# A change to a kernel

A Trainium2 kernel in Tile for eight cores. Each change is traced through the code before it is run; then its result is given, and at the end why.

## The inputs

From the reference program:

~~~python
D_MODEL = 1024
BATCH = 1
SEQ = 1024
DEPTH = 1
PLE_DIM = 256
NSA_HEADS = 8
NSA_GROUPS = 2
NSA_HPG = NSA_HEADS // NSA_GROUPS
HEAD_DIM = 64
CMP_LEN = 32
CMP_STRIDE = 16
CMP_HIDDEN = 256
SEL_LEN = 64
SEL_TOP = 16
WINDOW = 512
Q_BLOCK = 128
FORCE_SCORE = 1e4
CONV_CH = 512
CONV_WIDTH = 31
D_FF = 2816
FFN_CONV_WIDTH = 3
EPS = 1e-6
NEG = -1e30
NSA_Q = NSA_HEADS * HEAD_DIM
NSA_KV = 3 * 2 * NSA_GROUPS * HEAD_DIM
NSA_GATE = 3 * NSA_HEADS
CONV_IN = 2 * CONV_CH
MERGE = 2 * D_MODEL
N_IN = NSA_Q + NSA_KV + NSA_GATE + CONV_IN + MERGE
IN_SPLITS = (NSA_Q, NSA_Q + NSA_KV, NSA_Q + NSA_KV + NSA_GATE, NSA_Q + NSA_KV + NSA_GATE + CONV_IN)
kernel_name = "hybrid_nsa_conformer_convffn_ple"
~~~

## The kernel

This version passes the check below. Parts that the changes do not touch are left out, as marked.

~~~python
from concourse import mybir
import concourse.bass as bass
import contextlib
BF = mybir.dt.bfloat16
F32 = mybir.dt.float32
ALU = mybir.AluOpType
AF = mybir.ActivationFunctionType
AX = mybir.AxisListType
NEG = -1e30
EPS = 1e-6
G = [list(range(8))]
ALL = ("core_a", "core_b", "hbm")
KB = 1024
OFF = {
    "wzm": 0, "u2a": 0, "fa": 0, "wpg": 16 * KB, "won": 32 * KB, "wco": 40 * KB, "wout": 48 * KB, "wup": 64 * KB,
    "wpl": 75 * KB, "wdn": 79 * KB,
    "uT": 79 * KB, "w1k": 95 * KB, "w1v": 103 * KB, "wA": 111 * KB, "rawk": 120 * KB + 512, "rawv": 122 * KB + 512, "th": 124 * KB + 512,
    "xt": 127 * KB, "pts": 127 * KB, "ptw": 143 * KB, "xs0": 143 * KB, "xs1": 145 * KB, "junk": 147 * KB, "ptc": 153 * KB,
    "qa0": 155 * KB, "qa1": 157 * KB, "qa2": 159 * KB, "ka_s": 161 * KB, "ka_w": 163 * KB,
    "h1": 127 * KB, "h2": 131 * KB, "ct00": 135 * KB, "ct01": 137 * KB, "ct10": 139 * KB, "ct11": 141 * KB,
    "ge0": 143 * KB, "ge1": 145 * KB, "hs0": 147 * KB, "hs1": 149 * KB, "vb0": 151 * KB, "vb1": 153 * KB + 64,
    "hr0": 155 * KB + 128, "hr1": 157 * KB + 128, "hr2": 159 * KB + 128, "gth": 161 * KB + 128, "fin": 163 * KB + 128,
# ... lines 23 to 25 left out
}
def input_shard_spec():
    return {
        "p": (None, None, ALL, None),
        "conv_w": (None, None, ALL),
        "conv_b": (None, ALL),
    }
def kernel(tc, ins, outs):
    nc = tc.nc
    V, S, P, T = nc.vector, nc.scalar, nc.gpsimd, nc.tensor
    pid = nc.partition_id()
    grp = pid // 4
    st = contextlib.ExitStack()
    with st:
        cst = st.enter_context(tc.sbuf_pool(name="cst", bufs=1))
        mm = st.enter_context(tc.sbuf_pool(name="mm", bufs=1))
        def at(name, shape, dtype=BF):
            return mm.tile(shape, dtype, name=name, offset=OFF[name])
        def load(out, in_):
            nc.sync.dma_start(out=out, in_=in_)
        def rows(ap):
            return ap[(slice(None),) * len(ap.shape)].flatten().rearrange("(k p) -> k p", p=128)
        def wview(key):
            return ins[key][0].rearrange("(k p) n -> p k n", p=128)
        def exchange(out, in_, **kw):
            with tc.collective(replica_groups=G, shared_outs=[out], sems=1) as cc:
                (recv,) = cc.sems
                inc = cc.remote_dma_broadcast_einops(out, in_, remote_sem=recv, **kw)
                cc.wait_inc(recv, inc, acquire=[out])
        w_in = wview("w_in")
        gm = cst.tile([8, 128], BF, name="gm")
        load(gm[:], rows(ins["g_mix"]))
        xt = at("xt", [128, 8, 1024])
        for t in range(8):
            load(xt[:, t, :], ins["x"][0, t * 128:(t + 1) * 128, :])
        wA = at("wA", [128, 8, 600])
        def kvcol(j):
            return bass.ds(grp * 64 + (512 + j * 128), 64)
        for (o, c, n) in ((0, bass.ds(pid * 64, 64), 64), (64, kvcol(0), 64), (128, kvcol(2), 64), (192, kvcol(1), 64),
                          (256, kvcol(4), 64), (320, bass.ds(pid * 64 + 1304, 64), 64), (384, bass.ds(pid * 64 + 1816, 64), 64),
                          (448, kvcol(3), 64), (512, kvcol(5), 64), (576, slice(1280, 1304), 24)):
            load(wA[:, :, o:o + n], w_in[:, :, c])
        w1, w2 = {}, {}
        for kv in "kv":
# ... lines 70 to 73 left out
            w2[kv] = cst.tile([128, 2, 64], BF, name="w2" + kv)
            load(w2[kv][:], ins[f"w_cmp_{kv}2"][0].rearrange("(m p) n -> p m n", p=128))
        ident = cst.tile([128, 128], BF, name="ident")
        P.memset(ident[:], 0.0)
        P.affine_select(out=ident[:], in_=ident[:], pattern=[[-1, 128]], compare_op=ALU.not_equal, fill=1.0, base=0, channel_multiplier=1)
        mhalf = cst.tile([128, 1], F32, name="mhalf")
        P.memset(mhalf[:], -0.5)
        stg = cst.tile([72, 128], BF, name="stg")
        cw = cst.tile([32, 128], BF, name="cw")
        w4 = cst.tile([4, 2, 352], BF, name="w4")
        pl_ = nc.gpsimd.dma_start
        pl_(out=stg[40:56, :], in_=rows(ins["cmp_pos_k"]))
        pl_(out=stg[56:72, :], in_=rows(ins["cmp_pos_v"]))
        pl_(out=cw[0:31, :].rearrange("p (a b) -> p a b", a=2), in_=ins["conv_w"][0].unsqueeze(1).to_broadcast([31, 2, 64]))
        pl_(out=cw[31:32, :].rearrange("p (a b) -> p a b", a=2), in_=ins["conv_b"][:, :].unsqueeze(1).to_broadcast([1, 2, 64]))
        pl_(out=stg[24:28, :], in_=rows(ins["conv_ln_g"]))
        pl_(out=stg[28:32, :], in_=rows(ins["conv_ln_b"]))
        pl_(out=stg[32:40, :], in_=rows(ins["b_conv_out"]))
        pl_(out=stg[8:16, :], in_=rows(ins["g_ffn"]))
        pl_(out=stg[16:24, :], in_=rows(ins["g_ple"]))
        for gv in range(2):
            sl = bass.ds(pid * 352 + gv * 2816, 352)
            pl_(out=w4[0:3, gv, :], in_=ins["ffn_conv_w"][0, :, sl])
            pl_(out=w4[3:4, gv, :], in_=ins["ffn_conv_b"][:, sl])
        pl_(out=stg[0:8, :], in_=rows(ins["g_mix"]))
        wzm = at("wzm", [128, 8, 2048])
        for k in range(8):
            load(wzm[:, k, :], w_in[:, k, 2328:4376])
        def wtile(key, name, k0, n=1024):
            t = at(name, [128, k0, n])
            for k in range(0, k0, 2):
                load(t[:, k:k + 2, :], wview(key)[:, k:k + 2, :])
            return t
        wco = wtile("w_conv_out", "wco", 4)
        won = wtile("w_o_nsa", "won", 4)
        wout = wtile("w_out", "wout", 8)
        xo = cst.tile([128, 1024], BF, name="xo")
        load(xo[:], ins["x"][0, bass.ds(pid * 128, 128), :])
        pown = cst.tile([128, 256], BF, name="pown")
        load(pown[:], ins["p"][0, 0])
        wpl = wtile("w_ple", "wpl", 2)
        wup = at("wup", [128, 8, 704])
        for gv in range(2):
            for k in (0, 4):
                load(wup[:, k:k + 4, gv * 352:gv * 352 + 352], wview("w_up")[:, k:k + 4, bass.ds(pid * 352 + gv * 2816, 352)])
        mcaus = cst.tile([128, 128], BF, name="mcaus")
        P.memset(mcaus[:], 0.0)
        P.affine_select(out=mcaus[:], in_=mcaus[:], pattern=[[-1, 128]], compare_op=ALU.is_ge, fill=NEG, base=0, channel_multiplier=1)
        mwin = cst.tile([128, 128], BF, name="mwin")
        P.memset(mwin[:], 0.0)
        P.affine_select(out=mwin[:], in_=mwin[:], pattern=[[1, 128]], compare_op=ALU.is_gt, fill=NEG, base=0, channel_multiplier=-1)
        mcmp = cst.tile([128, 8, 63], BF, name="mcmp")
        P.memset(mcmp[:], 0.0)
        P.affine_select(out=mcmp[:], in_=mcmp[:], pattern=[[128, 8], [-16, 63]], compare_op=ALU.is_ge, fill=NEG, base=-31, channel_multiplier=1)
        nident = cst.tile([128, 128], BF, name="nident")
        P.tensor_scalar(out=nident[:], in0=ident[:], scalar1=-1.0, scalar2=None, op0=ALU.mult)
        def rstd_of(dst, src, mul, eps=EPS):
            tmp = cst.tile([128, 1], F32, name="rs_tmp", bufs=4)
            V.tensor_scalar(out=tmp[:], in0=src, scalar1=mul, scalar2=eps, op0=ALU.mult, op1=ALU.add)
            P.tensor_tensor(out=dst, in0=tmp[:], in1=mhalf[:], op=ALU.pow)
        psa = contextlib.ExitStack()
        pa = psa.enter_context(tc.psum_pool(name="pa", bufs=1))
        def bk(name, tag, dt=F32):
            return pa.tile([128, 512 if dt == F32 else 1024], dt, name=name, tag=tag, bufs={"m": 3, "s": 3, "e": 2}[tag])
        gmp = bk("gmp", "e", BF)
        T.transpose(gmp[:, 0:8], gm[:], ident[0:8, 0:8])
        gmT = cst.tile([128, 8], F32, name="gmT")
        V.tensor_copy(gmT[:], gmp[:, 0:8])
        uT = at("uT", [128, 8, 1024])
        ssq = cst.tile([128, 8], F32, name="ssq")
        rstd = cst.tile([128, 8], F32, name="rstd")
        junk = at("junk", [128, 1024])
        xs_ = [at("xs0", [128, 1024]), at("xs1", [128, 1024])]
        for t in range(8):
            S.activation(out=junk[:], in_=xt[:, t, :], func=AF.Square, accum_out=ssq[:, t:t + 1])
            rstd_of(rstd[:, t:t + 1], ssq[:, t:t + 1], 1.0 / 1024)
            xs = xs_[t % 2]
            V.tensor_scalar(out=xs[:], in0=xt[:, t, :], scalar1=rstd[:, t:t + 1], scalar2=None, op0=ALU.mult)
            tp = bk("tp", "s", BF)
            for k in range(8):
                T.transpose(tp[:, k * 128:(k + 1) * 128], xs[:, k * 128:(k + 1) * 128], ident[:])
            V.tensor_copy(uT[:, :, t * 128:(t + 1) * 128], tp[:].rearrange("p (k t) -> p k t", k=8))
        qa = [at(f"qa{b}", [65, 1024]) for b in range(3)]
        ka_s = at("ka_s", [65, 1024])
        ka_w = at("ka_w", [65, 1024])
        ka_c = cst.tile([65, 64], BF, name="ka_c")
        raw = {kv: at("raw" + kv, [128, 1024]) for kv in "kv"}
        th = at("th", [128, 1024])
        cP = cst.tile([128, 528], BF, name="cP")
        va = {b: cst.tile([128, 8, 65], BF, name="va" + b) for b in "sw"}
        vc = cst.tile([63, 65], BF, name="vc")
        P.memset(ka_s[64:65, :], 1.0)
        P.memset(ka_w[64:65, :], 1.0)
        P.memset(ka_c[64:65, :], 1.0)
        P.memset(cP[:, 0:16], 0.0)
        for b in "sw":
            P.memset(va[b][:, :, 64:65], 1.0)
        P.memset(vc[:, 64:65], 1.0)
        scaled = set()
        def scale_w(o, n):
            for k in range(8):
                V.tensor_scalar(out=wA[:, k, o:o + n], in0=wA[:, k, o:o + n], scalar1=gmT[:, k:k + 1], scalar2=None, op0=ALU.mult)
        def proj(col, n, h, p0=0):
            dst = bk("pj", "m")
            for k in range(8):
                T.matmul(dst[p0:p0 + n, :], lhsT=wA[:, k, col:col + n], rhs=uT[:, k, h * 512:(h + 1) * 512], start=(k == 0), stop=(k == 7))
            return dst
        scale_w(0, 256)
        for h in range(2):
            c = slice(h * 512, h * 512 + 512)
            t1 = proj(0, 128, h)
            S.mul(qa[0][0:64, c], t1[0:64, :], 0.125)
            V.tensor_copy(raw["k"][0:64, c], t1[64:128, :])
            if h == 0:
                S.copy(raw["k"][64:128, 0:511], t1[64:128, 1:512])
            else:
                S.copy(raw["k"][64:128, 511:1023], t1[64:128, :])
            t2 = proj(128, 128, h)
            V.tensor_copy(ka_s[0:64, c], t2[0:64, :])
            V.tensor_copy(raw["v"][0:64, c], t2[64:128, :])
            if h == 0:
                S.copy(raw["v"][64:128, 0:511], t2[64:128, 1:512])
            else:
                S.copy(raw["v"][64:128, 511:1023], t2[64:128, :])
        for b in (1, 2):
            P.tensor_copy(qa[b][0:64, :], qa[0][0:64, :])
        scale_w(256, 344)
        t3 = []
        for h in range(2):
            t4 = proj(384, 64, h, p0=64)
            S.activation(out=th[64:128, h * 512:h * 512 + 512], in_=t4[64:128, :], func=AF.Tanh, scale=0.5)
            t3 = proj(256, 128, h)
            V.tensor_copy(ka_w[0:64, h * 512:h * 512 + 512], t3[0:64, :])
            for par in range(2):
                V.scalar_tensor_tensor(out=cP[par * 64:par * 64 + 64, 16 + h * 256:272 + h * 256], in0=th[64:128, h * 512 + par:h * 512 + 512:2],
                                       scalar=1.0, in1=t3[64:128, par::2], op0=ALU.add, op1=ALU.mult)
        ka = {"s": ka_s, "w": ka_w}
        QI = {"c": 0, "s": 1, "w": 2}
        mx = {b: cst.tile([128, 8, 2], F32, name="mx" + b) for b in "csw"}
        for b in "csw":
            P.memset(mx[b][:], NEG)
        pt = {"s": at("pts", [128, 8, 1024]), "w": at("ptw", [128, 8, 640])}
        ptc = at("ptc", [63, 1024])
        def rowmax(b, i):
            sl = slice(i * 128, i * 128 + 128)
            if b == "c":
                sc = bk("sc", "s")
                T.matmul(sc[:, 0:63], lhsT=qa[0][0:64, sl], rhs=ka_c[0:64, 0:63], start=True, stop=False)
                T.matmul(sc[:, 0:63], lhsT=ident[:], rhs=mcmp[:, i, :], start=False, stop=True)
                V.reduce_max(out=mx["c"][:, i, 0:1], in_=sc[:, 0:63], axis=AX.X)
                return
            j0 = max(0, i - 4) if b == "w" else 0
            n = (i + 1 - j0) * 128
            for ci, c0 in enumerate(range(0, n, 512)):
                c1 = min(n, c0 + 512)
                masks = []
                if c1 == n:
                    masks.append((n - 128 - c0, mcaus))
                if b == "w" and i >= 4 and c0 == 0:
                    masks.append((0, mwin))
                sp = bk("sp", "s")
                T.matmul(sp[:, 0:c1 - c0], lhsT=qa[0][0:64, sl], rhs=ka[b][0:64, j0 * 128 + c0:j0 * 128 + c1], start=True, stop=not masks)
                for mi, (o, mk) in enumerate(masks):
                    T.matmul(sp[:, o:o + 128], lhsT=ident[:], rhs=mk[:], start=False, stop=mi == len(masks) - 1)
                V.reduce_max(out=mx[b][:, i, ci:ci + 1], in_=sp[:, 0:c1 - c0], axis=AX.X)
        def maxrow(b, h):
            mb_ = cst.tile([128, 4], BF, name="mb_", bufs=3)
            V.scalar_tensor_tensor(out=mb_[:], in0=mx[b][:, h * 4:h * 4 + 4, 0], scalar=-1e20, in1=mx[b][:, h * 4:h * 4 + 4, 1], op0=ALU.max, op1=ALU.max)
            mp = bk("mp", "e")
            for i in range(4):
                T.matmul(mp[64:65, i * 128:i * 128 + 128], lhsT=mb_[:, i:i + 1], rhs=nident[:], start=True, stop=True)
            S.copy(qa[QI[b]][64:65, h * 512:h * 512 + 512], mp[64:65, :])
        def expT(b, h):
            q = qa[QI[b]]
            if b == "c":
                cp = bk("cp", "e")
                T.matmul(cp[0:63, :], lhsT=ka_c[:, 0:63], rhs=q[:, h * 512:h * 512 + 512], start=True, stop=False)
                for i in range(4):
                    T.matmul(cp[0:63, i * 128:i * 128 + 128], lhsT=mcmp[:, h * 4 + i, :], rhs=ident[:], start=False, stop=i == 3)
                S.activation(out=ptc[:, h * 512:h * 512 + 512], in_=cp[0:63, :], func=AF.Exp)
                return
            for j in range(4 * h + 4):
                q0 = max(j * 128, h * 512)
                q1 = h * 512 + 512
                if b == "w":
                    q1 = min(q1, j * 128 + 640)
                n = q1 - q0
                if n <= 0:
                    continue
                masks = []
                if q0 == j * 128:
                    masks.append((0, mcaus))
                if b == "w" and q1 == j * 128 + 640:
                    masks.append((n - 128, mwin))
                ep = bk("ep", "e")
                T.matmul(ep[:, 0:n], lhsT=ka[b][:, j * 128:j * 128 + 128], rhs=q[:, q0:q1], start=True, stop=not masks)
                for mi, (o, mk) in enumerate(masks):
                    T.matmul(ep[:, o:o + 128], lhsT=mk[:], rhs=ident[:], start=False, stop=mi == len(masks) - 1)
                S.activation(out=pt[b][:, j, q0 - j * 128:q1 - j * 128], in_=ep[:, 0:n], func=AF.Exp)
        osend = cst.tile([128, 8, 64], BF, name="osend")
        gts = cst.tile([128, 8, 3], F32, name="gts")
        def pvsum(i):
            pv = bk("pv", "m")
            o3 = pv[:, 0:195].rearrange("p (b c) -> p b c", b=3)
            T.matmul(o3[:, 0, :], lhsT=ptc[:, i * 128:i * 128 + 128], rhs=vc[:], start=True, stop=True)
            for bi, b, j0 in ((1, "s", 0), (2, "w", max(0, i - 4))):
                for j in range(j0, i + 1):
                    o = (i - j) * 128
                    T.matmul(o3[:, bi, :], lhsT=pt[b][:, j, o:o + 128], rhs=va[b][:, j, :], start=(j == j0), stop=(j == i))
            fac = cst.tile([128, 3], F32, name="fac", bufs=2)
            V.tensor_scalar(out=fac[:], in0=o3[:, :, 64], scalar1=1e-30, scalar2=None, op0=ALU.max)
            V.reciprocal(fac[:], fac[:])
            V.tensor_mul(fac[:], fac[:], gts[:, i, :])
            ot = cst.tile([128, 64], F32, name="ot", bufs=2)
            V.tensor_scalar(out=ot[:], in0=o3[:, 0, 0:64], scalar1=fac[:, 0:1], scalar2=None, op0=ALU.mult)
            V.scalar_tensor_tensor(out=ot[:], in0=o3[:, 1, 0:64], scalar=fac[:, 1:2], in1=ot[:], op0=ALU.mult, op1=ALU.add)
            V.scalar_tensor_tensor(out=osend[:, i, :], in0=o3[:, 2, 0:64], scalar=fac[:, 2:3], in1=ot[:], op0=ALU.mult, op1=ALU.add)
# ... lines 291 to 309 left out
        FT = ((0, 128), (128, 128), (256, 96))
        for gv in range(2):
# ... lines 312 to 314 left out
        vec = cst.tile([128, 72], F32, name="vec")
        V.tensor_copy(vec[:], vecp[:, 0:72])
        cwT = cst.tile([128, 32], F32, name="cwT")
        V.tensor_copy(cwT[:], vecp[:, 128:160])
        fcw = cst.tile([128, 24], F32, name="fcw")
        for gv in range(2):
# ... lines 321 to 323 left out
        posb16 = cst.tile([128, 32], BF, name="posb16")
        V.tensor_copy(posb16[:], vecp[:, 40:72])
        lnh = cst.tile([128, 8], F32, name="lnh")
        V.tensor_scalar(out=lnh[:], in0=vec[:, 24:32], scalar1=0.5, scalar2=None, op0=ALU.mult)
        gt = cst.tile([128, 8, 3], F32, name="gt")
        for t0, n in ((0, 3), (3, 3), (6, 2)):
            vp = bk("vp", "m")
            v3 = vp[:, 0:n * 152].rearrange("p (t c) -> p t c", c=152)
            for i in range(n):
                t = t0 + i
                for k in range(8):
                    T.matmul(v3[:, i, :], lhsT=uT[:, k, t * 128:(t + 1) * 128], rhs=wA[:, k, 448:600], start=(k == 0), stop=(k == 7))
            V.tensor_copy(va["s"][:, t0:t0 + n, 0:64], v3[:, :, 0:64])
            S.copy(va["w"][:, t0:t0 + n, 0:64], v3[:, :, 64:128])
            v4 = v3[:, :, 128:152].rearrange("p t (j h) -> p t j h", h=8)
            S.activation(out=gt[:, t0:t0 + n, :].unsqueeze(3), in_=v4[:, :, :, bass.ds(pid, 1)], func=AF.Tanh, scale=0.5)
        V.tensor_scalar(out=gts[:], in0=gt[:], scalar1=0.5, scalar2=0.5, op0=ALU.mult, op1=ALU.add)
        for ki, kv in enumerate("kv"):
# ... lines 342 to 349 left out
            pb = cst.tile([128, 2], F32, name="pb", bufs=2)
            V.tensor_copy(pb[:], hp[:, 63:128:64])
            xh = cst.tile([128, 2, 63], F32, name="xh", bufs=2)
            for half in range(2):
                S.activation(out=xh[:, half, :], in_=hp[:, half * 64:half * 64 + 63], func=AF.Identity, bias=pb[:, half:half + 1])
            x2 = cst.tile([128, 2, 63], F32, name="x2", bufs=2)
# ... lines 356 to 360 left out
            hid = cst.tile([128, 2, 64], BF, name="hidc", bufs=2)
# ... lines 362 to 377 left out
        uo = cst.tile([128, 8, 128], BF, name="uo")
        V.tensor_tensor(out=uo[:], in0=uT[:, :, bass.ds(pid * 128, 128)], in1=gmT[:].unsqueeze(2).to_broadcast([128, 8, 128]), op=ALU.mult)
        wexp = cst.tile([128, 16, 2], F32, name="wexp")
        P.memset(wexp[:], 0.0)
        for (p0, d0, d1, j, c0) in ((0, 0, 16, 0, 0), (0, 1, 16, 1, 1), (64, 0, 15, 0, 1), (64, 0, 16, 1, 0)):
            P.tensor_scalar(out=wexp[p0:p0 + 64, d0:d1, j], in0=cwT[p0:p0 + 64, c0:c0 + 2 * (d1 - d0) - 1:2], scalar1=0.5, scalar2=None, op0=ALU.mult)
        i2 = cst.tile([128, 64], F32, name="i2")
        P.tensor_add(i2[:], ident[:, 0:64], ident[:, 64:128])
        wd = cst.tile([128, 16, 2, 64], BF, name="wd")
        P.tensor_tensor(out=wd[:].rearrange("p a b c -> p (a b) c"),
                        in0=wexp[:].rearrange("p a b -> p (a b)").unsqueeze(2).to_broadcast([128, 32, 64]),
                        in1=i2[:].unsqueeze(1).to_broadcast([128, 32, 64]), op=ALU.mult)
        cvp = bk("cvp", "m")
        for d in range(16):
            T.matmul(cvp[:], lhsT=wd[:, d].rearrange("p a b -> p (a b)"), rhs=cP[:, 1 + d:513 + d], start=(d == 0), stop=(d == 15))
        cT = cst.tile([64, 1024], BF, name="cT")
        for par in range(2):
            S.activation(out=cT[:, par::2], in_=cvp[par * 64:par * 64 + 64, :], func=AF.Identity, bias=cwT[par * 64:par * 64 + 64, 31:32])
        crec = cst.tile([64, 8, 128], BF, name="crec")
# ... lines 397 to 399 left out
        orec = cst.tile([128, 8, 64], BF, name="orec")
        exchange(orec[:], osend[:], rearrange="R p S f -> S p R f")
        tg = cst.tile([128, 16, 128], BF, name="tg")
        for q4 in (2, 3, 0, 1):
            zp = bk("zp", "m")
            for m in range(4):
                for k in range(8):
                    c = q4 * 512 + m * 128
                    T.matmul(zp[:, m * 128:m * 128 + 128], lhsT=wzm[:, k, c:c + 128], rhs=uo[:, k, :], start=(k == 0), stop=(k == 7))
            S.activation(out=tg[:, q4 * 4:q4 * 4 + 4, :].rearrange("p a b -> p (a b)"), in_=zp[:], func=AF.Tanh, scale=0.5)
        ctp = bk("ctp", "m", BF)
        for r in range(8):
            T.transpose(ctp[:, r * 64:r * 64 + 64], crec[:, r, :], ident[0:64, 0:64])
        cs = cst.tile([128, 512], BF, name="cs")
        V.tensor_copy(cs[:], ctp[:, 0:512])
        stats = cst.tile([128, V.BN_STATS_DIM], F32, name="stats")
        V.bn_stats(out=stats[:], in_=cs[:])
        mv = cst.tile([128, V.BN_AGGR_DIM], F32, name="mv")
        V.bn_aggr(out=mv[:], in_=stats[:])
        lr = cst.tile([128, 1], F32, name="lr")
        rstd_of(lr[:], mv[:, 1:2], 1.0)
        cn = cst.tile([128, 512], BF, name="cn")
        V.tensor_scalar(out=cn[:], in0=cs[:], scalar1=mv[:, 0:1], scalar2=lr[:], op0=ALU.subtract, op1=ALU.mult)
        cnp = bk("cnp", "m", BF)
        for k in range(4):
            T.transpose(cnp[:, k * 128:k * 128 + 128], cn[:, k * 128:k * 128 + 128], ident[:])
        yh = cst.tile([128, 4, 128], F32, name="yh")
        for k in range(4):
            V.tensor_scalar(out=yh[:, k, :], in0=cnp[:, k * 128:k * 128 + 128], scalar1=lnh[:, k:k + 1], scalar2=lnh[:, 4 + k:5 + k], op0=ALU.mult, op1=ALU.add)
        thc = cst.tile([128, 4, 128], BF, name="thc")
        S.activation(out=thc[:], in_=yh[:], func=AF.Tanh)
        ca = cst.tile([128, 4, 128], BF, name="ca")
        V.scalar_tensor_tensor(out=ca[:], in0=thc[:], scalar=1.0, in1=yh[:], op0=ALU.add, op1=ALU.mult)
        mb = cst.tile([128, 8, 128], BF, name="mb")
        for hf in range(2):
            yp = bk("yp", "m")
# ... lines 436 to 440 left out
            yb = cst.tile([128, 4, 128], BF, name="yb", bufs=2)
# ... lines 442 to 445 left out
        psa.close()
        pb_ = st.enter_context(tc.psum_pool(name="pb", bufs=1, reuse_waits="tile"))
        def b1(name, dt=F32):
            return pb_.tile([128, 512 if dt == F32 else 1024], dt, name=name, tag="b1", bufs=2)
        def acc(name):
            return [pb_.tile([128, 512], F32, name=name + str(i), tag=f"acc{i}") for i in range(2)]
# ... lines 452 to 458 left out
        pT = cst.tile([128, 2, 128], BF, name="pT")
# ... lines 460 to 467 left out
        of = orec[:].rearrange("p r f -> p (r f)")
# ... lines 469 to 473 left out
        for hf in range(2):
# ... lines 475 to 482 left out
        sq1 = cst.tile([128, 2], F32, name="sq1")
# ... lines 484 to 490 left out
        def rs_of(sq, name, f=1.0):
            s1 = cst.tile([128, 1], F32, name=name + "s")
            V.tensor_add(s1[:], sq[:, 0:1], sq[:, 1:2])
            r = cst.tile([128, 1], F32, name=name)
            rstd_of(r[:], s1[:], f / 1024, f * EPS)
            return r
        r1 = rs_of(sq1, "r1")
        u2a = at("u2a", [128, 2, 8, 4, 128])
        for hf in range(2):
# ... lines 500 to 519 left out
        for i, (o, n) in enumerate(FT):
            cv = []
            vps = {}
            for gv in range(2):
                vps[gv] = [pb_.tile([128, 512], F32, name="vup", tag="v", bufs=4) for _ in range(2)]
# ... lines 525 to 551 left out
        sq2 = cst.tile([128, 2], F32, name="sq2")
# ... lines 553 to 557 left out
        for hf in range(2):
# ... lines 559 to 570 left out
        r2 = rs_of(sq2, "r2", 4.0)
# ... lines 572 to 574 left out
        sq3 = cst.tile([128, 2], F32, name="sq3")
# ... lines 576 to 593 left out
~~~

## The check

Each version is built for the chip and then run in the instruction-level simulator with its race detector on. The run must end, and the outputs must be finite and agree with the reference within bounds. A version can fail by a data race, a semaphore race, a deadlock, NaN or inf, wrong values, a read of memory that it has not written, or a refusal by the build. The simulator fills memory that was never written with NaN and refuses most reads of bytes that still belong to an earlier tile. Tile gives a tile its slot at its first write; tiles of one tag take their slots in the order in which the code first writes them, while other ready work may be reordered; a deadlock over slots is found when the kernel is built.

## Change 1, to the kernel above

~~~diff
--- before.py
+++ after.py
@@ -14,9 +14,9 @@
 OFF = {
     "wzm": 0, "u2a": 0, "fa": 0, "wpg": 16 * KB, "won": 32 * KB, "wco": 40 * KB, "wout": 48 * KB, "wup": 64 * KB,
     "wpl": 75 * KB, "wdn": 79 * KB,
-    "uT": 79 * KB, "w1k": 95 * KB, "w1v": 103 * KB, "wA": 111 * KB, "rawk": 120 * KB + 512, "rawv": 122 * KB + 512, "th": 124 * KB + 512,
-    "xt": 127 * KB, "pts": 127 * KB, "ptw": 143 * KB, "xs0": 143 * KB, "xs1": 145 * KB, "junk": 147 * KB, "ptc": 153 * KB,
-    "qa0": 155 * KB, "qa1": 157 * KB, "qa2": 159 * KB, "ka_s": 161 * KB, "ka_w": 163 * KB,
+    "w1k": 79 * KB, "w1v": 87 * KB, "rawk": 95 * KB, "rawv": 97 * KB, "wcv": 99 * KB,
+    "rec2": 0, "crv": 4 * KB, "s2": 6 * KB, "s3": 10 * KB, "sc": 13 * KB, "th": 15 * KB, "xs": 16 * KB, "junk": 18 * KB, "s1": 20 * KB,
+    "wat": 127 * KB, "pts": 127 * KB, "ptw": 143 * KB, "ptc": 153 * KB, "rec": 155 * KB,
     "h1": 127 * KB, "h2": 131 * KB, "ct00": 135 * KB, "ct01": 137 * KB, "ct10": 139 * KB, "ct11": 141 * KB,
     "ge0": 143 * KB, "ge1": 145 * KB, "hs0": 147 * KB, "hs1": 149 * KB, "vb0": 151 * KB, "vb1": 153 * KB + 64,
     "hr0": 155 * KB + 128, "hr1": 157 * KB + 128, "hr2": 159 * KB + 128, "gth": 161 * KB + 128, "fin": 163 * KB + 128,
@@ -34,7 +34,6 @@
     nc = tc.nc
     V, S, P, T = nc.vector, nc.scalar, nc.gpsimd, nc.tensor
     pid = nc.partition_id()
-    grp = pid // 4
     st = contextlib.ExitStack()
     with st:
         cst = st.enter_context(tc.sbuf_pool(name="cst", bufs=1))
@@ -53,18 +52,43 @@
                 inc = cc.remote_dma_broadcast_einops(out, in_, remote_sem=recv, **kw)
                 cc.wait_inc(recv, inc, acquire=[out])
         w_in = wview("w_in")
+        xo = cst.tile([128, 1024], BF, name="xo")
+        load(xo[:], ins["x"][0, bass.ds(pid * 128, 128), :])
         gm = cst.tile([8, 128], BF, name="gm")
         load(gm[:], rows(ins["g_mix"]))
-        xt = at("xt", [128, 8, 1024])
-        for t in range(8):
-            load(xt[:, t, :], ins["x"][0, t * 128:(t + 1) * 128, :])
-        wA = at("wA", [128, 8, 600])
-        def kvcol(j):
-            return bass.ds(grp * 64 + (512 + j * 128), 64)
-        for (o, c, n) in ((0, bass.ds(pid * 64, 64), 64), (64, kvcol(0), 64), (128, kvcol(2), 64), (192, kvcol(1), 64),
-                          (256, kvcol(4), 64), (320, bass.ds(pid * 64 + 1304, 64), 64), (384, bass.ds(pid * 64 + 1816, 64), 64),
-                          (448, kvcol(3), 64), (512, kvcol(5), 64), (576, slice(1280, 1304), 24)):
-            load(wA[:, :, o:o + n], w_in[:, :, c])
+        wat = at("wat", [128, 8, 1304])
+        for k in range(0, 8, 2):
+            load(wat[:, k:k + 2, 0:512], w_in[:, k:k + 2, 0:512])
+        for j in (2, 4):
+            c = slice(512 + j * 128, 640 + j * 128)
+            load(wat[:, :, c], w_in[:, :, c])
+        for c in (slice(512, 768), slice(896, 1024), slice(1152, 1304)):
+            load(wat[:, :, c], w_in[:, :, c])
+        ident = cst.tile([128, 128], BF, name="ident")
+        P.memset(ident[:], 0.0)
+        P.affine_select(out=ident[:], in_=ident[:], pattern=[[-1, 128]], compare_op=ALU.not_equal, fill=1.0, base=0, channel_multiplier=1)
+        mhalf = cst.tile([128, 1], F32, name="mhalf")
+        P.memset(mhalf[:], -0.5)
+        wcv = at("wcv", [128, 8, 1024])
+        for k in range(0, 8, 2):
+            load(wcv[:, k:k + 2, :], w_in[:, k:k + 2, 1304:2328])
+        stg = cst.tile([72, 128], BF, name="stg")
+        cw = cst.tile([32, 128], BF, name="cw")
+        w4 = cst.tile([4, 2, 352], BF, name="w4")
+        load(stg[40:56, :], rows(ins["cmp_pos_k"]))
+        load(stg[56:72, :], rows(ins["cmp_pos_v"]))
+        load(cw[0:31, :].rearrange("p (a b) -> p a b", a=2), ins["conv_w"][0].unsqueeze(1).to_broadcast([31, 2, 64]))
+        load(cw[31:32, :].rearrange("p (a b) -> p a b", a=2), ins["conv_b"][:, :].unsqueeze(1).to_broadcast([1, 2, 64]))
+        load(stg[24:28, :], rows(ins["conv_ln_g"]))
+        load(stg[28:32, :], rows(ins["conv_ln_b"]))
+        load(stg[32:40, :], rows(ins["b_conv_out"]))
+        load(stg[8:16, :], rows(ins["g_ffn"]))
+        load(stg[16:24, :], rows(ins["g_ple"]))
+        for gv in range(2):
+            sl = bass.ds(pid * 352 + gv * 2816, 352)
+            load(w4[0:3, gv, :], ins["ffn_conv_w"][0, :, sl])
+            load(w4[3:4, gv, :], ins["ffn_conv_b"][:, sl])
+        load(stg[0:8, :], rows(ins["g_mix"]))
         w1, w2 = {}, {}
         for kv in "kv":
             w1[kv] = at("w1" + kv, [128, 16, 256])
@@ -73,49 +97,6 @@
                 load(w1[kv][:, i * 8:i * 8 + 8, :], src[:, i * 8:i * 8 + 8, :])
             w2[kv] = cst.tile([128, 2, 64], BF, name="w2" + kv)
             load(w2[kv][:], ins[f"w_cmp_{kv}2"][0].rearrange("(m p) n -> p m n", p=128))
-        ident = cst.tile([128, 128], BF, name="ident")
-        P.memset(ident[:], 0.0)
-        P.affine_select(out=ident[:], in_=ident[:], pattern=[[-1, 128]], compare_op=ALU.not_equal, fill=1.0, base=0, channel_multiplier=1)
-        mhalf = cst.tile([128, 1], F32, name="mhalf")
-        P.memset(mhalf[:], -0.5)
-        stg = cst.tile([72, 128], BF, name="stg")
-        cw = cst.tile([32, 128], BF, name="cw")
-        w4 = cst.tile([4, 2, 352], BF, name="w4")
-        pl_ = nc.gpsimd.dma_start
-        pl_(out=stg[40:56, :], in_=rows(ins["cmp_pos_k"]))
-        pl_(out=stg[56:72, :], in_=rows(ins["cmp_pos_v"]))
-        pl_(out=cw[0:31, :].rearrange("p (a b) -> p a b", a=2), in_=ins["conv_w"][0].unsqueeze(1).to_broadcast([31, 2, 64]))
-        pl_(out=cw[31:32, :].rearrange("p (a b) -> p a b", a=2), in_=ins["conv_b"][:, :].unsqueeze(1).to_broadcast([1, 2, 64]))
-        pl_(out=stg[24:28, :], in_=rows(ins["conv_ln_g"]))
-        pl_(out=stg[28:32, :], in_=rows(ins["conv_ln_b"]))
-        pl_(out=stg[32:40, :], in_=rows(ins["b_conv_out"]))
-        pl_(out=stg[8:16, :], in_=rows(ins["g_ffn"]))
-        pl_(out=stg[16:24, :], in_=rows(ins["g_ple"]))
-        for gv in range(2):
-            sl = bass.ds(pid * 352 + gv * 2816, 352)
-            pl_(out=w4[0:3, gv, :], in_=ins["ffn_conv_w"][0, :, sl])
-            pl_(out=w4[3:4, gv, :], in_=ins["ffn_conv_b"][:, sl])
-        pl_(out=stg[0:8, :], in_=rows(ins["g_mix"]))
-        wzm = at("wzm", [128, 8, 2048])
-        for k in range(8):
-            load(wzm[:, k, :], w_in[:, k, 2328:4376])
-        def wtile(key, name, k0, n=1024):
-            t = at(name, [128, k0, n])
-            for k in range(0, k0, 2):
-                load(t[:, k:k + 2, :], wview(key)[:, k:k + 2, :])
-            return t
-        wco = wtile("w_conv_out", "wco", 4)
-        won = wtile("w_o_nsa", "won", 4)
-        wout = wtile("w_out", "wout", 8)
-        xo = cst.tile([128, 1024], BF, name="xo")
-        load(xo[:], ins["x"][0, bass.ds(pid * 128, 128), :])
-        pown = cst.tile([128, 256], BF, name="pown")
-        load(pown[:], ins["p"][0, 0])
-        wpl = wtile("w_ple", "wpl", 2)
-        wup = at("wup", [128, 8, 704])
-        for gv in range(2):
-            for k in (0, 4):
-                load(wup[:, k:k + 4, gv * 352:gv * 352 + 352], wview("w_up")[:, k:k + 4, bass.ds(pid * 352 + gv * 2816, 352)])
         mcaus = cst.tile([128, 128], BF, name="mcaus")
         P.memset(mcaus[:], 0.0)
         P.affine_select(out=mcaus[:], in_=mcaus[:], pattern=[[-1, 128]], compare_op=ALU.is_ge, fill=NEG, base=0, channel_multiplier=1)
@@ -134,91 +115,117 @@
         psa = contextlib.ExitStack()
         pa = psa.enter_context(tc.psum_pool(name="pa", bufs=1))
         def bk(name, tag, dt=F32):
-            return pa.tile([128, 512 if dt == F32 else 1024], dt, name=name, tag=tag, bufs={"m": 3, "s": 3, "e": 2}[tag])
+            return pa.tile([128, 512 if dt == F32 else 1024], dt, name=name, tag=tag, bufs={"m": 2, "s": 3, "e": 2, "z": 1}[tag])
         gmp = bk("gmp", "e", BF)
         T.transpose(gmp[:, 0:8], gm[:], ident[0:8, 0:8])
         gmT = cst.tile([128, 8], F32, name="gmT")
         V.tensor_copy(gmT[:], gmp[:, 0:8])
-        uT = at("uT", [128, 8, 1024])
-        ssq = cst.tile([128, 8], F32, name="ssq")
-        rstd = cst.tile([128, 8], F32, name="rstd")
+        ssq = cst.tile([128, 1], F32, name="ssq")
+        rstd = cst.tile([128, 1], F32, name="rstd")
         junk = at("junk", [128, 1024])
-        xs_ = [at("xs0", [128, 1024]), at("xs1", [128, 1024])]
-        for t in range(8):
-            S.activation(out=junk[:], in_=xt[:, t, :], func=AF.Square, accum_out=ssq[:, t:t + 1])
-            rstd_of(rstd[:, t:t + 1], ssq[:, t:t + 1], 1.0 / 1024)
-            xs = xs_[t % 2]
-            V.tensor_scalar(out=xs[:], in0=xt[:, t, :], scalar1=rstd[:, t:t + 1], scalar2=None, op0=ALU.mult)
+        S.activation(out=junk[:], in_=xo[:], func=AF.Square, accum_out=ssq[:])
+        rstd_of(rstd[:], ssq[:], 1.0 / 1024)
+        xs = at("xs", [128, 1024])
+        V.tensor_scalar(out=xs[:], in0=xo[:], scalar1=rstd[:], scalar2=None, op0=ALU.mult)
+        uo = cst.tile([128, 8, 128], BF, name="uo")
+        for hf in range(2):
             tp = bk("tp", "s", BF)
-            for k in range(8):
-                T.transpose(tp[:, k * 128:(k + 1) * 128], xs[:, k * 128:(k + 1) * 128], ident[:])
-            V.tensor_copy(uT[:, :, t * 128:(t + 1) * 128], tp[:].rearrange("p (k t) -> p k t", k=8))
-        qa = [at(f"qa{b}", [65, 1024]) for b in range(3)]
-        ka_s = at("ka_s", [65, 1024])
-        ka_w = at("ka_w", [65, 1024])
+            for k in range(4):
+                T.transpose(tp[:, k * 128:(k + 1) * 128], xs[:, (hf * 4 + k) * 128:(hf * 4 + k + 1) * 128], ident[:])
+            V.tensor_tensor(out=uo[:, hf * 4:hf * 4 + 4, :], in0=tp[:, 0:512].rearrange("p (k t) -> p k t", k=4),
+                            in1=gmT[:, hf * 4:hf * 4 + 4].unsqueeze(2).to_broadcast([128, 4, 128]), op=ALU.mult)
+        rec = at("rec", [65, 8, 5, 128])
+        rec2 = at("rec2", [64, 8, 256])
+        rec3 = cst.tile([128, 8, 136], BF, name="rec3")
+        s1 = at("s1", [64, 8, 384])
+        s2 = at("s2", [64, 8, 256])
+        s3 = at("s3", [128, 8, 136])
+        raw = {kv: at("raw" + kv, [128, 1024]) for kv in "kv"}
+        cP = cst.tile([128, 528], BF, name="cP")
         ka_c = cst.tile([65, 64], BF, name="ka_c")
-        raw = {kv: at("raw" + kv, [128, 1024]) for kv in "kv"}
-        th = at("th", [128, 1024])
-        cP = cst.tile([128, 528], BF, name="cP")
-        va = {b: cst.tile([128, 8, 65], BF, name="va" + b) for b in "sw"}
         vc = cst.tile([63, 65], BF, name="vc")
-        P.memset(ka_s[64:65, :], 1.0)
-        P.memset(ka_w[64:65, :], 1.0)
+        P.memset(s3[:, :, 64:130:65], 1.0)
+        P.memset(rec[64:65, :, 1:3, :], 1.0)
         P.memset(ka_c[64:65, :], 1.0)
         P.memset(cP[:, 0:16], 0.0)
-        for b in "sw":
-            P.memset(va[b][:, :, 64:65], 1.0)
         P.memset(vc[:, 64:65], 1.0)
-        scaled = set()
-        def scale_w(o, n):
+        def proj(name, tag, w, cols):
+            ps = bk(name, tag)
             for k in range(8):
-                V.tensor_scalar(out=wA[:, k, o:o + n], in0=wA[:, k, o:o + n], scalar1=gmT[:, k:k + 1], scalar2=None, op0=ALU.mult)
-        def proj(col, n, h, p0=0):
-            dst = bk("pj", "m")
-            for k in range(8):
-                T.matmul(dst[p0:p0 + n, :], lhsT=wA[:, k, col:col + n], rhs=uT[:, k, h * 512:(h + 1) * 512], start=(k == 0), stop=(k == 7))
-            return dst
-        scale_w(0, 256)
+                for m, c in enumerate(cols):
+                    T.matmul(ps[:, m * 128:m * 128 + 128], lhsT=w[:, k, c:c + 128], rhs=uo[:, k, :], start=(k == 0 and m == 0),
+                             stop=(k == 7 and m == len(cols) - 1))
+            return ps
+        pq = proj("pq", "m", wat, (0, 128, 256, 384))
+        pk = proj("pk", "m", wat, (768, 1024))
+        S.mul(s1[:, 0::2, 0:128], pq[0:64, :].rearrange("p (m t) -> p m t", m=4), 0.125)
+        V.tensor_scalar(out=s1[:, 1::2, 0:128], in0=pq[64:128, :].rearrange("p (m t) -> p m t", m=4), scalar1=0.125, scalar2=None, op0=ALU.mult)
+        S.copy(s1[:, 0:4, 128:384], pk[0:64, 0:256].unsqueeze(1).to_broadcast([64, 4, 256]))
+        V.tensor_copy(s1[:, 4:8, 128:384], pk[64:128, 0:256].unsqueeze(1).to_broadcast([64, 4, 256]))
+        pv_ = bk("pvv", "s")
+        for k in range(8):
+            T.matmul(pv_[:, 0:128], lhsT=uo[:, k, :], rhs=wat[:, k, 896:1024], start=(k == 0), stop=False)
+            T.matmul(pv_[:, 128:280], lhsT=uo[:, k, :], rhs=wat[:, k, 1152:1304], start=False, stop=(k == 7))
+        th24 = cst.tile([128, 24], F32, name="th24")
+        S.activation(out=th24[:], in_=pv_[:, 256:280], func=AF.Tanh, scale=0.5)
+        for b in range(2):
+            eng = (S.copy, V.tensor_copy)[b]
+            eng(s3[:, :, b * 65:b * 65 + 64].rearrange("p (g h) c -> p g h c", g=2),
+                pv_[:, b * 128:b * 128 + 128].rearrange("p (g c) -> p g c", g=2).unsqueeze(2).to_broadcast([128, 2, 4, 64]))
+        V.tensor_scalar(out=th24[:], in0=th24[:], scalar1=0.5, scalar2=0.5, op0=ALU.mult, op1=ALU.add)
+        g24 = th24[:].rearrange("p (j s) -> p s j", j=3)
+        V.tensor_copy(s3[:, :, 130:133], g24)
+        V.tensor_sub(s3[:, :, 133:136], g24, s3[:, :, 130:133])
+        pc = proj("pc", "m", wat, (512, 640))
+        S.copy(s2[:, 0:4, :], pc[0:64, 0:256].unsqueeze(1).to_broadcast([64, 4, 256]))
+        V.tensor_copy(s2[:, 4:8, :], pc[64:128, 0:256].unsqueeze(1).to_broadcast([64, 4, 256]))
+        with tc.collective(replica_groups=G, shared_outs=[rec[0:64, :, 0:3, :], rec2[:], rec3[:]], sems=3) as cc:
+            for sem, o, i in zip(cc.sems, (rec[0:64, :, 0:3, :].rearrange("p r a t -> p r (a t)"), rec3[:], rec2[:]), (s1[:], s3[:], s2[:])):
+                inc = cc.remote_dma_broadcast_einops(o, i, remote_sem=sem, rearrange="R p S f -> S p R f")
+                cc.wait_inc(sem, inc, acquire=[o])
+        pval = proj("pval", "m", wcv, (0, 128, 256, 384))
+        pgt = proj("pgt", "z", wcv, (512, 640, 768, 896))
+        th = at("th", [128, 512])
+        S.activation(out=th[:], in_=pgt[:], func=AF.Tanh, scale=0.5)
+        sc_ = at("sc", [64, 8, 128])
         for h in range(2):
-            c = slice(h * 512, h * 512 + 512)
-            t1 = proj(0, 128, h)
-            S.mul(qa[0][0:64, c], t1[0:64, :], 0.125)
-            V.tensor_copy(raw["k"][0:64, c], t1[64:128, :])
-            if h == 0:
-                S.copy(raw["k"][64:128, 0:511], t1[64:128, 1:512])
-            else:
-                S.copy(raw["k"][64:128, 511:1023], t1[64:128, :])
-            t2 = proj(128, 128, h)
-            V.tensor_copy(ka_s[0:64, c], t2[0:64, :])
-            V.tensor_copy(raw["v"][0:64, c], t2[64:128, :])
-            if h == 0:
-                S.copy(raw["v"][64:128, 0:511], t2[64:128, 1:512])
-            else:
-                S.copy(raw["v"][64:128, 511:1023], t2[64:128, :])
-        for b in (1, 2):
-            P.tensor_copy(qa[b][0:64, :], qa[0][0:64, :])
-        scale_w(256, 344)
-        t3 = []
-        for h in range(2):
-            t4 = proj(384, 64, h, p0=64)
-            S.activation(out=th[64:128, h * 512:h * 512 + 512], in_=t4[64:128, :], func=AF.Tanh, scale=0.5)
-            t3 = proj(256, 128, h)
-            V.tensor_copy(ka_w[0:64, h * 512:h * 512 + 512], t3[0:64, :])
-            for par in range(2):
-                V.scalar_tensor_tensor(out=cP[par * 64:par * 64 + 64, 16 + h * 256:272 + h * 256], in0=th[64:128, h * 512 + par:h * 512 + 512:2],
-                                       scalar=1.0, in1=t3[64:128, par::2], op0=ALU.add, op1=ALU.mult)
-        ka = {"s": ka_s, "w": ka_w}
-        QI = {"c": 0, "s": 1, "w": 2}
+            r = slice(h * 64, h * 64 + 64)
+            V.scalar_tensor_tensor(out=sc_[:, h::2, :], in0=th[r, :].rearrange("p (m t) -> p m t", m=4), scalar=1.0,
+                                   in1=pval[r, :].rearrange("p (m t) -> p m t", m=4), op0=ALU.add, op1=ALU.mult)
+        crv = at("crv", [64, 8, 128])
+        exchange(crv[:], sc_[:], rearrange="R p S f -> S p R f")
+        for a in (3, 4):
+            P.tensor_copy(rec[0:64, :, a, :], rec[0:64, :, 0, :])
+        wzm = at("wzm", [128, 4, 8, 512])
+        for q4 in (2, 3, 0, 1):
+            for k in (0, 4):
+                load(wzm[:, q4, k:k + 4, :], w_in[:, k:k + 4, 2328 + q4 * 512:2840 + q4 * 512])
+        def wtile(key, name, k0, n=1024):
+            t = at(name, [128, k0, n])
+            for k in range(0, k0, 2):
+                load(t[:, k:k + 2, :], wview(key)[:, k:k + 2, :])
+            return t
+        wco = wtile("w_conv_out", "wco", 4)
+        won = wtile("w_o_nsa", "won", 4)
+        wout = wtile("w_out", "wout", 8)
+        pown = cst.tile([128, 256], BF, name="pown")
+        load(pown[:], ins["p"][0, 0])
+        wpl = wtile("w_ple", "wpl", 2)
+        wup = at("wup", [128, 8, 704])
+        for gv in range(2):
+            for k in (0, 4):
+                load(wup[:, k:k + 4, gv * 352:gv * 352 + 352], wview("w_up")[:, k:k + 4, bass.ds(pid * 352 + gv * 2816, 352)])
+        KI = {"s": 1, "w": 2}
+        QI = {"s": 0, "w": 3, "c": 4}
         mx = {b: cst.tile([128, 8, 2], F32, name="mx" + b) for b in "csw"}
         for b in "csw":
             P.memset(mx[b][:], NEG)
         pt = {"s": at("pts", [128, 8, 1024]), "w": at("ptw", [128, 8, 640])}
         ptc = at("ptc", [63, 1024])
         def rowmax(b, i):
-            sl = slice(i * 128, i * 128 + 128)
             if b == "c":
                 sc = bk("sc", "s")
-                T.matmul(sc[:, 0:63], lhsT=qa[0][0:64, sl], rhs=ka_c[0:64, 0:63], start=True, stop=False)
+                T.matmul(sc[:, 0:63], lhsT=rec[0:64, i, 0, :], rhs=ka_c[0:64, 0:63], start=True, stop=False)
                 T.matmul(sc[:, 0:63], lhsT=ident[:], rhs=mcmp[:, i, :], start=False, stop=True)
                 V.reduce_max(out=mx["c"][:, i, 0:1], in_=sc[:, 0:63], axis=AX.X)
                 return
@@ -232,7 +239,7 @@
                 if b == "w" and i >= 4 and c0 == 0:
                     masks.append((0, mwin))
                 sp = bk("sp", "s")
-                T.matmul(sp[:, 0:c1 - c0], lhsT=qa[0][0:64, sl], rhs=ka[b][0:64, j0 * 128 + c0:j0 * 128 + c1], start=True, stop=not masks)
+                T.matmul(sp[:, 0:c1 - c0], lhsT=rec[0:64, i, 0, :], rhs=rec[0:64, j0 + c0 // 128:j0 + c1 // 128, KI[b], :], start=True, stop=not masks)
                 for mi, (o, mk) in enumerate(masks):
                     T.matmul(sp[:, o:o + 128], lhsT=ident[:], rhs=mk[:], start=False, stop=mi == len(masks) - 1)
                 V.reduce_max(out=mx[b][:, i, ci:ci + 1], in_=sp[:, 0:c1 - c0], axis=AX.X)
@@ -242,12 +249,12 @@
             mp = bk("mp", "e")
             for i in range(4):
                 T.matmul(mp[64:65, i * 128:i * 128 + 128], lhsT=mb_[:, i:i + 1], rhs=nident[:], start=True, stop=True)
-            S.copy(qa[QI[b]][64:65, h * 512:h * 512 + 512], mp[64:65, :])
+            S.copy(rec[64:65, h * 4:h * 4 + 4, QI[b], :], mp[64:65, :].rearrange("p (i t) -> p i t", i=4))
         def expT(b, h):
-            q = qa[QI[b]]
+            q = rec[:, :, QI[b], :]
             if b == "c":
                 cp = bk("cp", "e")
-                T.matmul(cp[0:63, :], lhsT=ka_c[:, 0:63], rhs=q[:, h * 512:h * 512 + 512], start=True, stop=False)
+                T.matmul(cp[0:63, :], lhsT=ka_c[:, 0:63], rhs=q[:, h * 4:h * 4 + 4, :], start=True, stop=False)
                 for i in range(4):
                     T.matmul(cp[0:63, i * 128:i * 128 + 128], lhsT=mcmp[:, h * 4 + i, :], rhs=ident[:], start=False, stop=i == 3)
                 S.activation(out=ptc[:, h * 512:h * 512 + 512], in_=cp[0:63, :], func=AF.Exp)
@@ -266,12 +273,11 @@
                 if b == "w" and q1 == j * 128 + 640:
                     masks.append((n - 128, mwin))
                 ep = bk("ep", "e")
-                T.matmul(ep[:, 0:n], lhsT=ka[b][:, j * 128:j * 128 + 128], rhs=q[:, q0:q1], start=True, stop=not masks)
+                T.matmul(ep[:, 0:n], lhsT=rec[:, j, KI[b], :], rhs=q[:, q0 // 128:q1 // 128, :], start=True, stop=not masks)
                 for mi, (o, mk) in enumerate(masks):
                     T.matmul(ep[:, o:o + 128], lhsT=mk[:], rhs=ident[:], start=False, stop=mi == len(masks) - 1)
                 S.activation(out=pt[b][:, j, q0 - j * 128:q1 - j * 128], in_=ep[:, 0:n], func=AF.Exp)
         osend = cst.tile([128, 8, 64], BF, name="osend")
-        gts = cst.tile([128, 8, 3], F32, name="gts")
         def pvsum(i):
             pv = bk("pv", "m")
             o3 = pv[:, 0:195].rearrange("p (b c) -> p b c", b=3)
@@ -279,7 +285,7 @@
             for bi, b, j0 in ((1, "s", 0), (2, "w", max(0, i - 4))):
                 for j in range(j0, i + 1):
                     o = (i - j) * 128
-                    T.matmul(o3[:, bi, :], lhsT=pt[b][:, j, o:o + 128], rhs=va[b][:, j, :], start=(j == j0), stop=(j == i))
+                    T.matmul(o3[:, bi, :], lhsT=pt[b][:, j, o:o + 128], rhs=rec3[:, j, (bi - 1) * 65:bi * 65], start=(j == j0), stop=(j == i))
             fac = cst.tile([128, 3], F32, name="fac", bufs=2)
             V.tensor_scalar(out=fac[:], in0=o3[:, :, 64], scalar1=1e-30, scalar2=None, op0=ALU.max)
             V.reciprocal(fac[:], fac[:])
@@ -325,19 +331,14 @@
         V.tensor_copy(posb16[:], vecp[:, 40:72])
         lnh = cst.tile([128, 8], F32, name="lnh")
         V.tensor_scalar(out=lnh[:], in0=vec[:, 24:32], scalar1=0.5, scalar2=None, op0=ALU.mult)
-        gt = cst.tile([128, 8, 3], F32, name="gt")
-        for t0, n in ((0, 3), (3, 3), (6, 2)):
-            vp = bk("vp", "m")
-            v3 = vp[:, 0:n * 152].rearrange("p (t c) -> p t c", c=152)
-            for i in range(n):
-                t = t0 + i
-                for k in range(8):
-                    T.matmul(v3[:, i, :], lhsT=uT[:, k, t * 128:(t + 1) * 128], rhs=wA[:, k, 448:600], start=(k == 0), stop=(k == 7))
-            V.tensor_copy(va["s"][:, t0:t0 + n, 0:64], v3[:, :, 0:64])
-            S.copy(va["w"][:, t0:t0 + n, 0:64], v3[:, :, 64:128])
-            v4 = v3[:, :, 128:152].rearrange("p t (j h) -> p t j h", h=8)
-            S.activation(out=gt[:, t0:t0 + n, :].unsqueeze(3), in_=v4[:, :, :, bass.ds(pid, 1)], func=AF.Tanh, scale=0.5)
-        V.tensor_scalar(out=gts[:], in0=gt[:], scalar1=0.5, scalar2=0.5, op0=ALU.mult, op1=ALU.add)
+        for ki, kv in enumerate("kv"):
+            r2 = rec2[:, :, ki * 128:ki * 128 + 128]
+            V.tensor_copy(raw[kv][0:64, :].rearrange("p (r t) -> p r t", r=8), r2)
+            P.tensor_copy(raw[kv][64:128, 0:1023], raw[kv][0:64, 1:1024])
+        gts = cst.tile([128, 8, 3], F32, name="gts")
+        V.tensor_add(gts[:], rec3[:, :, 130:133], rec3[:, :, 133:136])
+        for par in range(2):
+            V.tensor_copy(cP[par * 64:par * 64 + 64, 16:528], crv[:].rearrange("p r t -> p (r t)")[:, par::2])
         for ki, kv in enumerate("kv"):
             hp = bk("hp", "m")
             for half in range(2):
@@ -375,8 +376,6 @@
         for h in range(2):
             maxrow("c", h)
             expT("c", h)
-        uo = cst.tile([128, 8, 128], BF, name="uo")
-        V.tensor_tensor(out=uo[:], in0=uT[:, :, bass.ds(pid * 128, 128)], in1=gmT[:].unsqueeze(2).to_broadcast([128, 8, 128]), op=ALU.mult)
         wexp = cst.tile([128, 16, 2], F32, name="wexp")
         P.memset(wexp[:], 0.0)
         for (p0, d0, d1, j, c0) in ((0, 0, 16, 0, 0), (0, 1, 16, 1, 1), (64, 0, 15, 0, 1), (64, 0, 16, 1, 0)):
@@ -387,7 +386,7 @@
         P.tensor_tensor(out=wd[:].rearrange("p a b c -> p (a b) c"),
                         in0=wexp[:].rearrange("p a b -> p (a b)").unsqueeze(2).to_broadcast([128, 32, 64]),
                         in1=i2[:].unsqueeze(1).to_broadcast([128, 32, 64]), op=ALU.mult)
-        cvp = bk("cvp", "m")
+        cvp = bk("cvp", "z")
         for d in range(16):
             T.matmul(cvp[:], lhsT=wd[:, d].rearrange("p a b -> p (a b)"), rhs=cP[:, 1 + d:513 + d], start=(d == 0), stop=(d == 15))
         cT = cst.tile([64, 1024], BF, name="cT")
@@ -401,13 +400,12 @@
         exchange(orec[:], osend[:], rearrange="R p S f -> S p R f")
         tg = cst.tile([128, 16, 128], BF, name="tg")
         for q4 in (2, 3, 0, 1):
-            zp = bk("zp", "m")
+            zp = bk("zp", "z")
             for m in range(4):
                 for k in range(8):
-                    c = q4 * 512 + m * 128
-                    T.matmul(zp[:, m * 128:m * 128 + 128], lhsT=wzm[:, k, c:c + 128], rhs=uo[:, k, :], start=(k == 0), stop=(k == 7))
+                    T.matmul(zp[:, m * 128:m * 128 + 128], lhsT=wzm[:, q4, k, m * 128:m * 128 + 128], rhs=uo[:, k, :], start=(k == 0), stop=(k == 7))
             S.activation(out=tg[:, q4 * 4:q4 * 4 + 4, :].rearrange("p a b -> p (a b)"), in_=zp[:], func=AF.Tanh, scale=0.5)
-        ctp = bk("ctp", "m", BF)
+        ctp = bk("ctp", "z", BF)
         for r in range(8):
             T.transpose(ctp[:, r * 64:r * 64 + 64], crec[:, r, :], ident[0:64, 0:64])
         cs = cst.tile([128, 512], BF, name="cs")
@@ -420,7 +418,7 @@
         rstd_of(lr[:], mv[:, 1:2], 1.0)
         cn = cst.tile([128, 512], BF, name="cn")
         V.tensor_scalar(out=cn[:], in0=cs[:], scalar1=mv[:, 0:1], scalar2=lr[:], op0=ALU.subtract, op1=ALU.mult)
-        cnp = bk("cnp", "m", BF)
+        cnp = bk("cnp", "z", BF)
         for k in range(4):
             T.transpose(cnp[:, k * 128:k * 128 + 128], cn[:, k * 128:k * 128 + 128], ident[:])
         yh = cst.tile([128, 4, 128], F32, name="yh")
@@ -432,7 +430,7 @@
         V.scalar_tensor_tensor(out=ca[:], in0=thc[:], scalar=1.0, in1=yh[:], op0=ALU.add, op1=ALU.mult)
         mb = cst.tile([128, 8, 128], BF, name="mb")
         for hf in range(2):
-            yp = bk("yp", "m")
+            yp = bk("yp", "z")
             for m in range(4):
                 c = (hf * 4 + m) * 128
                 for k in range(4):
~~~

### Trace

1. Hunks in order.
 - `OFF`: the regions for `uT`, `wA`, `xt`, `qa*`, `ka_*` go. `wat`, `wcv`, `rec`, `rec2`, `crv`, `s1`, `s2`, `s3`, `sc`, `xs` come, and `w1*`, `raw*`, `th`, `junk` move.
 - `grp` goes. `xo` loads first, `wat` and `wcv` replace `wA`, and the small loads move from the GpSimd queue to sync.
 - `bk` tags become m 2, s 3, e 2, z 1.
 - Normalisation covers the core's own 128 tokens, giving `uo`. Projections go to `s1`, `s2`, `s3`; one collective has three semaphores; conv goes through `sc_` into `crv`.
 - `wzm` becomes `[128, 4, 8, 512]`, loaded after the exchanges.
 - Attention reads `rec` and `rec3`. `raw`, `gts` and `cP` fill from received tiles. `cvp`, `zp`, `ctp`, `cnp`, `yp` use tag z.

2. Region bytes.
 - `rec2` is 8·256·2 = 4 KiB, 0–4; `crv` 4–6; `s2` 6–10; `s3` 2176 B from 10, ending at 12.125; `sc` 13–15; `th` 512·2, 15–16; `xs` 16–18; `junk` 18–20; `s1` 8·384·2 = 6 KiB, 20–26.
 - `w1k` 79–87, `w1v` 87–95, `rawk` 95–97, `rawv` 97–99, `wcv` 16 KiB, 99–115.
 - `wat` is 8·1304·2 = 20864 B, 127–147.375. `rec` is 8·5·128·2 = 10 KiB, 155–165.
 - None of the tiles live together in the projection phase overlap. `wat` shares bytes with `pts` and `ptw`, whose first writes in `expT` depend on exchanged data and follow the `wat` reads.

3. `wzm` covers 0–32 KiB, so over `rec2`, `crv` and the send buffers `s1`, `s2`, `s3` and `sc`. Its loads stand before `r2 = rec2[...]` and the read of `crv`. Does this deadlock or hand out live bytes? Tile gives the slot at the first write, and a release depends on all accessors, later ones included. So the first load (q4 = 2) waits for `V.tensor_copy(raw[kv]...)` and the `cP` copies. Those need the receives and free space at 95–99 KiB; none needs `wzm`, `wco` or `wout`. The first user of `wzm` is `zp`, later still. No cycle follows, since ready work may pass the load.

4. May `wzm` overwrite `s1` while this core's outgoing copy still reads it? `cc.wait_inc(sem, inc, acquire=[o])` concerns arrival, not local source reads. The Trainium skill says a DMA's data is complete only at its full semaphore count. `i` is an operand of the broadcast instruction, so it is an accessor of `s1` and its release depends on that instruction. The internals of the collective are not printed; this leaves some risk and no shown fault.

5. Columns of `wat`: 0:512, 768:896, 1024:1152, 512:768, 896:1024, 1152:1304. All 1304 are written. Old `kvcol(0)` = 512 and `kvcol(1)` = 640 match `pc`; 768 and 1024 match `pk`; 896 and 1152 match the values; 1280:1304 are the last 24 of the 152 in `pv_[:, 128:280]`.

6. PSUM flags in `proj`: k=0, m=0 starts; m=1..3 at k=0 have start False. The Trainium skill's PSUM page says `first_mm` clears the bits of the whole bank in the written quadrants, and a later matmul overwrites where the bit is clear. M = 128 covers all four quadrants. So k=0, m=1 overwrites columns 128:256, and k=1..7 add. `pv_` does the same with 0:128, then 128:280. Correct sums.

7. Head order: chunk m of `pq` holds head 2m on partitions 0:64 and 2m+1 on 64:128. `s1[:, 0::2]` and `s1[:, 1::2]` place them. Groups go to heads 0:4 and 4:8, matching the removed `pid // 4`. With `"R p S f -> S p R f"`, receiver S gets token block R at index R. Each 384 row is q, ks, kw, that is a = 0, 1, 2, matching `KI`.

8. Row 64 of `rec`: a = 1:3 is memset to 1.0; a = 0, 3, 4 are written by `maxrow` through `QI`. Partitions 0:64 of a = 3, 4 come from `P.tensor_copy` out of a = 0. `expT("s")` reads all 65 rows at a = 0 and 1, each written. Remote writes touch 0:64 only, so the memset is disjoint.

9. `s3`: the memset `64:130:65` hits 64 and 129; values fill 0:64 and 65:129; gates fill 130:133 and the residual 133:136, so 136 columns are all written. `pvsum` takes 0:65 for s and 65:130 for w, each with its ones column last. `"p (j s) -> p s j"` gives each head its three gates, and `gts` adds main and residual parts. `tensor_sub` reads two SBUF inputs from the same quadrant, so no different-quadrant hazard arises.

10. Conv: `sc_[:, h::2, :]` holds cores 2m+h; value columns 0:512 and gates 512:1024 of `wcv` match 1304 and 1816. `th` is in SBUF and `pval` in PSUM, so only one tensor input comes from PSUM. `crv` flattened gives tokens, and `par::2` gives 512 entries for `cP[.., 16:528]`, as in the replaced loop: h=0 filled 16:272 and h=1 272:528.

11. `raw` upper half: `P.tensor_copy(raw[kv][64:128, 0:1023], raw[kv][0:64, 1:1024])` shifts partitions on GpSimd, SBUF only. The Trainium skill does not say whether that shift is refused. Column 1023 was unwritten in the replaced lines too (`511:1023`). The reads of lines 342 to 349 are left out but unchanged.

12. Operand shapes: `rhs=rec[0:64, j0 + c0 // 128:j0 + c1 // 128, KI[b], :]` is [64, n/128, 128] against a flat `sp[:, 0:n]`. For i = 0: 1·128 = 128. For i = 5, s: n = 768, chunks of 512 (four blocks) and 256 (two). For i = 7, w: j0 = 3, n = 640, blocks 3:7 then 7:8. Counts agree and the pattern has two free dimensions; whether the builder demands equal rank is not printed.

13. Banks: 2 + 3 + 2 + 1 = 8. Tag z in order: `pgt`, read by tanh; `cvp`, read into `cT`; four `zp`; `ctp`; `cnp`; two `yp`. Each is read before the next is needed. Could `zp` hold z while `cvp` waits? The code order puts `cvp` first, and `wzm` waits only for `rec2`, `crv` and the send buffers, all upstream of `zp`. In tag m, `pq` and `pk` have immediate readers, then `pc` and `pval`. Left-out users of m cannot be counted.

14. Semaphores: each of the three broadcasts has its own semaphore, and each core sends before it waits on the same one. No wait is shared between increments. `acquire=[o]` names a merged view of the same `rec` bytes as `shared_outs`.

15. cst growth: `rec3` adds 2176 B, the two `va` drop 2080 B, `th24` replaces `gt`. Tens of bytes net.

16. Weighing: data placement, ones rows, accumulation and gates all agree. The riskiest access is `wzm` over `rec2`, `crv` and the send buffers, closed by its first write waiting for `V.tensor_copy(raw[kv][0:64, :]...)` and the `cP` copies through slot release. Remaining doubt lies with source completion of the broadcasts and the multi-dimension matmul operands. The forecast is that the version would pass.

Verdict before the run: it passes the check (chance of passing: 70 in 100).

### Result

The version passed the check.

## Why change 1 passed

A near version deadlocked:

~~~text
concourse.bass_interp.DeadlockException: Deadlock detected!
Tile rec2_236 (needed by I-347, InstRemoteDMABroadcastHostgenTriggerAnt from kernel.py::198) is waiting for a slot of tag 'offset=0 bytes=4096 bufs=1 align_bytes=32' of pool 'mm' (bufs=1); live tiles on the bytes of that tag's free slots: wzm_160.
Tile s3_240 (needed by I-246, InstMemset from kernel.py::166) is waiting for a slot of tag 'offset=10240 bytes=2176 bufs=1 align_bytes=32' of pool 'mm' (bufs=1); live tiles on the bytes of that tag's free slots: wzm_160.
[cut]
~~~

From that version to this one (the hunks that bear on the fault; 3 others are left out):

~~~diff
--- before.py
+++ after.py
@@ -98,23 +98,4 @@
             w2[kv] = cst.tile([128, 2, 64], BF, name="w2" + kv)
             load(w2[kv][:], ins[f"w_cmp_{kv}2"][0].rearrange("(m p) n -> p m n", p=128))
-        wzm = at("wzm", [128, 4, 8, 512])
-        for q4 in (2, 3, 0, 1):
-            for k in (0, 4):
-                load(wzm[:, q4, k:k + 4, :], w_in[:, k:k + 4, 2328 + q4 * 512:2840 + q4 * 512])
-        def wtile(key, name, k0, n=1024):
-            t = at(name, [128, k0, n])
-            for k in range(0, k0, 2):
-                load(t[:, k:k + 2, :], wview(key)[:, k:k + 2, :])
-            return t
-        wco = wtile("w_conv_out", "wco", 4)
-        won = wtile("w_o_nsa", "won", 4)
-        wout = wtile("w_out", "wout", 8)
-        pown = cst.tile([128, 256], BF, name="pown")
-        load(pown[:], ins["p"][0, 0])
-        wpl = wtile("w_ple", "wpl", 2)
-        wup = at("wup", [128, 8, 704])
-        for gv in range(2):
-            for k in (0, 4):
-                load(wup[:, k:k + 4, gv * 352:gv * 352 + 352], wview("w_up")[:, k:k + 4, bass.ds(pid * 352 + gv * 2816, 352)])
         mcaus = cst.tile([128, 128], BF, name="mcaus")
         P.memset(mcaus[:], 0.0)
@@ -213,4 +197,23 @@
         for a in (3, 4):
             P.tensor_copy(rec[0:64, :, a, :], rec[0:64, :, 0, :])
+        wzm = at("wzm", [128, 4, 8, 512])
+        for q4 in (2, 3, 0, 1):
+            for k in (0, 4):
+                load(wzm[:, q4, k:k + 4, :], w_in[:, k:k + 4, 2328 + q4 * 512:2840 + q4 * 512])
+        def wtile(key, name, k0, n=1024):
+            t = at(name, [128, k0, n])
+            for k in range(0, k0, 2):
+                load(t[:, k:k + 2, :], wview(key)[:, k:k + 2, :])
+            return t
+        wco = wtile("w_conv_out", "wco", 4)
+        won = wtile("w_o_nsa", "won", 4)
+        wout = wtile("w_out", "wout", 8)
+        pown = cst.tile([128, 256], BF, name="pown")
+        load(pown[:], ins["p"][0, 0])
+        wpl = wtile("w_ple", "wpl", 2)
+        wup = at("wup", [128, 8, 704])
+        for gv in range(2):
+            for k in (0, 4):
+                load(wup[:, k:k + 4, gv * 352:gv * 352 + 352], wview("w_up")[:, k:k + 4, bass.ds(pid * 352 + gv * 2816, 352)])
         KI = {"s": 1, "w": 2}
         QI = {"s": 0, "w": 3, "c": 4}
~~~

The riskiest place is the reuse of bytes 0 to 26 KiB. `"wzm": 0` with shape `[128, 4, 8, 512]` covers 0 to 32 KiB, and inside it lie `rec2` (0 to 4), `crv` (4 to 6), `s2`, `s3`, `sc`, `th`, `xs`, `junk` and `s1` (20 to 26).

By the rule stated under "The check", a tile takes its slot at its first write. In the passing version the first `load(wzm[:, q4, k:k + 4, :], ...)` stands after both exchanges and after every write of those small tiles. They take the bytes first, and the load waits for their last accessors, the latest being `V.tensor_copy(raw[kv][0:64, :]...)` on `rec2` and the `cP` copies from `crv`. None of these needs `wzm`, whose first reader is `zp`, so the waiting has no cycle.

The near version had the `wzm` loads before the mask memsets. There `wzm_160` took 0 to 32 KiB first. Its message shows the rest: `rec2_236` and `s3_240` wait for bytes held by live `wzm_160`. `wzm` is released only after the `zp` matmuls. In the code of change 1 those cannot come first: `zp` takes the one slot of tag z after `cvp`, and `cvp` reads `cP`, which is filled from `crv` at 4 to 6 KiB, inside `wzm`. The message is cut and does not name that link.

The gate tiles `th24` and `gts` come from pool `cst`, so they hold none of the bytes that the message names.

On a chip. No chip run of this version is shown, and a pass in the simulator leaves that open.

The trace in hindsight. The forecast was right. Step 3 decided it: the `wzm` load stands after the small tiles' writes and waits for `rec2` and `crv` readers that do not need `wzm`. The near run confirms the reverse placement deadlocks.

The count in step 9 holds: 2 + 64 + 64 + 3 + 3 = 136. Step 13 is false in one word, at "`wzm` waits only for `rec2`, `crv` and the send buffers": `th`, `xs` and `junk`, at 15 to 20 KiB, also lie under `wzm`. Their accessors do not need `wzm` either, so the forecast is not touched.

The pass settles, for the simulator, the doubts of step 4 (send source reuse), step 11 (GpSimd partition shift) and step 12 (multi-dimension `rhs`). Steps 11 and 13 rested partly on left-out lines.

To carry over. When a change gives a large weight tile a fixed offset over short-lived tiles that its own readers depend on, check that its first load stands in the code after the first writes of all of them, and that none of their readers needs the large tile.
